# A change to a kernel

A Trainium2 kernel in raw Bass for eight cores. Each change is traced through the code before it is run; then its result is given, and at the end why.

## The inputs

From the reference program:

~~~python
D_MODEL = 1024
BATCH = 4
SEQ = 4096
DEPTH = 1
HEAD_DIM = 128
N_HEADS_DN = 4
N_HEADS_MOBA = 4
D_DN = N_HEADS_DN * HEAD_DIM
D_MOBA = N_HEADS_MOBA * HEAD_DIM
D_MIX = D_DN + D_MOBA
CONV_K = 4
DN_CHUNK = 64
MOBA_BLOCK = 256
MOBA_TOPK = 3
MOBA_Q_CHUNK = 64
ROPE_THETA = 10000.0
N_GROUPS = 4
EXPERTS_PER_GROUP = 4
N_EXPERTS = N_GROUPS * EXPERTS_PER_GROUP
TOPK_IN_GROUP = 2
D_EXPERT = 256
LN_EPS = 1e-5
RMS_EPS = 1e-6
NEG_INF = -1e30
DEEPNORM_ALPHA = (2 * DEPTH) ** 0.25
DEEPNORM_BETA = (8 * DEPTH) ** -0.25
IN_PROJ_SIZES = (D_DN, D_DN, D_DN, D_DN, N_HEADS_DN, N_HEADS_DN, D_MOBA, D_MOBA, D_MOBA)
IN_PROJ_SPLITS = tuple(sum(IN_PROJ_SIZES[:i + 1]) for i in range(len(IN_PROJ_SIZES) - 1))
D_IN_PROJ = sum(IN_PROJ_SIZES)
def setup_inputs(seed: int = 0) -> dict:
    key = jax.random.key(seed)
    ks = jax.random.split(key, 20)
    f32 = jnp.float32
    x = jax.random.normal(ks[0], (BATCH, SEQ, D_MODEL), f32)
    col_scale = np.ones((D_IN_PROJ,), np.float32)
    col_scale[2 * D_DN:3 * D_DN] = DEEPNORM_BETA
    col_scale[D_IN_PROJ - D_MOBA:] = DEEPNORM_BETA
    w_in = (jax.random.normal(ks[1], (DEPTH, D_MODEL, D_IN_PROJ), f32) * D_MODEL ** -0.5
            * jnp.asarray(col_scale))
    conv_w = jax.random.normal(ks[2], (DEPTH, CONV_K, 3 * D_DN), f32) * CONV_K ** -0.5
    a_log = jnp.log(jax.random.uniform(ks[3], (DEPTH, N_HEADS_DN), f32, minval=1.0, maxval=16.0))
    dt_bias = 1.0 + 0.1 * jax.random.normal(ks[4], (DEPTH, N_HEADS_DN), f32)
    dn_norm_w = 1.0 + 0.02 * jax.random.normal(ks[5], (DEPTH, HEAD_DIM), f32)
    w_out = jax.random.normal(ks[6], (DEPTH, D_MIX, D_MODEL), f32) * D_MIX ** -0.5 * DEEPNORM_BETA
    ln1_g = 1.0 + 0.02 * jax.random.normal(ks[7], (DEPTH, D_MODEL), f32)
    ln1_b = 0.02 * jax.random.normal(ks[8], (DEPTH, D_MODEL), f32)
    router_w1 = jax.random.normal(ks[9], (DEPTH, D_MODEL, N_GROUPS), f32) * D_MODEL ** -0.5
    router_b1 = 0.01 * jax.random.normal(ks[10], (DEPTH, N_GROUPS), f32)
    router_w2 = (jax.random.normal(ks[11], (DEPTH, N_GROUPS, D_MODEL, EXPERTS_PER_GROUP), f32)
                 * D_MODEL ** -0.5)
    router_b2 = 0.01 * jax.random.normal(ks[12], (DEPTH, N_GROUPS, EXPERTS_PER_GROUP), f32)
    expert_w_gate = (jax.random.normal(ks[13], (DEPTH, N_EXPERTS, D_MODEL, D_EXPERT), f32)
                     * D_MODEL ** -0.5)
    expert_w_up = (jax.random.normal(ks[14], (DEPTH, N_EXPERTS, D_MODEL, D_EXPERT), f32)
                   * D_MODEL ** -0.5 * DEEPNORM_BETA)
    expert_w_down = (jax.random.normal(ks[15], (DEPTH, N_EXPERTS, D_EXPERT, D_MODEL), f32)
                     * D_EXPERT ** -0.5 * DEEPNORM_BETA)
    ln2_g = 1.0 + 0.02 * jax.random.normal(ks[16], (DEPTH, D_MODEL), f32)
    ln2_b = 0.02 * jax.random.normal(ks[17], (DEPTH, D_MODEL), f32)
    return {'x': x, 'w_in': w_in, 'conv_w': conv_w, 'a_log': a_log, 'dt_bias': dt_bias,
            'dn_norm_w': dn_norm_w, 'w_out': w_out, 'ln1_g': ln1_g, 'ln1_b': ln1_b,
            'router_w1': router_w1, 'router_b1': router_b1, 'router_w2': router_w2,
            'router_b2': router_b2, 'expert_w_gate': expert_w_gate, 'expert_w_up': expert_w_up,
            'expert_w_down': expert_w_down, 'ln2_g': ln2_g, 'ln2_b': ln2_b}
~~~

## The kernel

This version passes the check below. Parts that the changes do not touch are left out, as marked.

~~~python
import contextlib
import numpy as np
import concourse.bass as bass
import concourse.mybir as mybir
from concourse.bass_utils import run_bass_kernel_spmd
AF = mybir.ActivationFunctionType
ALU = mybir.AluOpType
AX = mybir.AxisListType
F32 = mybir.dt.float32
BF16 = mybir.dt.bfloat16
D = 1024
T = 4096
TOWN = 2048
NT_OWN = TOWN // 128
# ... lines 15 to 18 left out
BIG = 30000.0
NH = 4
HD = 128
SCALE = HD ** -0.5
NBLK = 16
NTL = T // 128
# ... lines 25 to 40 left out
    C.d_ident = di('c_ident', [128, 128])
    C.d_xown = di('x_own', [TOWN, D])
    C.d_wout = di('w_out', [128, 8, D])
    C.d_ln = [di('ln%d' % i, [128, D]) for i in range(4)]
    C.d_wr = di('w_r', [128, 8, 20])
    C.d_rb = di('b_r', [128, 20])
    C.d_we = di('w_e', [NEXP * 128, 3 * 8 * DEXP])
    C.d_crt = di('c_rt', [128, 40])
    C.d_tri = di('c_tri', [128, 128])
    C.d_pad = di('c_pad', [128, D + 8])
    C.d_xT = di('xT', [NTG, 128, 8, 512])
    C.d_wsl = di('w_sl', [20, 128, 8, 128])
    C.d_wtk = di('w_tk', [2, 128, 8, 512])
    C.d_wba = di('w_ba', [128, 8, 8])
    C.d_cos = di('c_cos', [128, T])
    C.d_sin = di('c_sin', [128, T])
    C.d_prot = di('c_prot', [128, 128])
    C.d_cbias = di('c_cbias', [128, NT_OWN, NBLK])
    C.d_caus = di('c_caus', [128, 512])
    C.d_vone = di('c_vone', [128, NTL * NH])
    C.d_cw = di('c_w', [128, 12, 4])
    C.d_adt = di('a_dt', [128, 8])
    C.d_nw = di('n_w', [128, 1])
    C.d_masks = di('c_masks', [4, 128, 128])
    C.d_nmask = di('c_nmask', [128, 128])
    C.s_kn = ds('s_kn', [NBLK, 128, NH, 256])
    C.s_vc = ds('s_vc', [NBLK, 128, NH, 256])
    C.s_qn = ds('s_qn', [NBLK // 2, 128, NH, 256])
    C.s_zs = ds('s_zs', [NT_OWN, 128, 512])
    C.s_we = ds('s_we', [NEXP * 128, 3 * 8 * DEXP])
    C.s_gr = nc.dram_tensor('s_gr', [NTL * NH, 128], F32, kind="Internal").ap()
    C.s_hx = nc.dram_tensor('s_hx', [NTILE * TS, ROW], F32, kind="Internal").ap()
    C.d_out = nc.dram_tensor('out', [TOWN, D], F32, kind="ExternalOutput").ap()
# ... lines 74 to 120 left out
    same = (idx[:, None] // 64) == (idx[None, :] // 64)
# ... lines 122 to 128 left out
def host_core(inp, b, s):
# ... lines 130 to 136 left out
    half = HD // 2
# ... lines 138 to 163 left out
        for what, on in (('conv', self.conv), ('norm', self.norm), ('rope', self.rope), ('tok', self.tok), ('halo', self.halo), (kind, True)):
# ... lines 165 to 170 left out
def stage_proj(nc, C, sb, sem):
    banks = C.banks
    units = proj_units()
# ... lines 174 to 177 left out
    f2 = lambda name, shape, dt: [sb('%s%d' % (name, i), shape, dt) for i in range(2)]
# ... lines 179 to 191 left out
    kT, qT, V = C.kT, C.qT, C.V
# ... lines 193 to 506 left out
def owned(t):
    return (t // 2) % 2 == 1
def local(t):
    return (t // 4) * 2 + t % 2
def stage_mix(nc, C, sb, sem):
    banks, bank_bf = C.banks, C.bank_bf
    S, AO, H0, H1, H2, SV, SP, SO = banks
    S_bf, AO_bf, H0_bf, H2_bf, SO_bf = bank_bf[0], bank_bf[1], bank_bf[2], bank_bf[4], bank_bf[7]
    kT, qT, V, yT, bg = C.kT, C.qT, C.V, C.yT, C.bg
    NT4 = NTL * NH
    f2 = lambda name, shape, dt: [sb('%s%d' % (name, i), shape, dt) for i in range(2)]
    masks = sb('masks', [128, 4, 128], F32)
    nmask = sb('nmask', [128, 128], F32)
    adt, nA, nw = sb('adt', [128, 8], F32), sb('nA', [128, NH], F32), sb('nw', [128, 2], F32)
# ... lines 521 to 530 stand in the diff
    sp1, sp2, sp3 = (sb(n, [128, NTL, NH], F32) for n in ('sp1', 'sp2', 'sp3'))
    ex = sb('ex', [128, 4, NTL, NH], F32)
    kn = [sb('mkn%d' % i, [128, NH, 256], BF16) for i in range(3)]
    vc = [sb('mvc%d' % i, [128, NH, 256], BF16) for i in range(3)]
# ... lines 535 to 555 stand in the diff
    lq = [sem('lq%d' % i) for i in range(2)]
    c_km, c_ga, c_sp, c_be, c_gg, c_gp, c_ex, c_bw, c_sa, c_nA, c_r2, c_lr, c_br, c_q2 = (
        sem(n) for n in ('c_km', 'c_ga', 'c_sp', 'c_be', 'c_gg', 'c_gp', 'c_ex', 'c_bw', 'c_sa', 'c_nA', 'c_r2', 'c_lr', 'c_br', 'c_q2'))
    c_gt, c_gmx, c_gs, c_gb, c_bt, c_bT, c_nw, c_s0 = (sem(n) for n in ('c_gt', 'c_gmx', 'c_gs', 'c_gb', 'c_bt', 'c_bT', 'c_nw', 'c_s0'))
    p_kk, p_tr, p_b, p_qk, p_qt, p_ha, p_hb, p_hy, p_wt, c_gtr = (
        sem(n) for n in ('p_kk', 'p_tr', 'p_b', 'p_qk', 'p_qt', 'p_ha', 'p_hb', 'p_hy', 'p_wt', 'c_gtr'))
    e_dm, e_b, e_a, e_qt, e_wt, e_eg = (sem(n) for n in ('e_dm', 'e_b', 'e_a', 'e_qt', 'e_wt', 'e_eg'))
    d_a0, d_sc, d_qk, d_bb, d_y = (sem(n) for n in ('d_a0', 'd_sc', 'd_qk', 'd_bb', 'd_y'))
    g_z, g_db, g_dq, g_y1, g_qd = (sem(n) for n in ('g_z', 'g_db', 'g_dq', 'g_y1', 'g_qd'))
    s_ws, s_kv, s_o, s_yt = (sem(n) for n in ('s_ws', 's_kv', 's_o', 's_yt'))
    n_vn, n_sq, n_ln, n_rs, n_y = (sem(n) for n in ('n_vn', 'n_sq', 'n_ln', 'n_rs', 'n_y'))
    v_bf, v_32, v_rs, v_oz = (sem(n) for n in ('v_bf', 'v_32', 'v_rs', 'v_oz'))
    l_sg, l_y = sem('l_sg'), sem('l_y')
    t_sc, t_ex, t_pv, t_rc, t_yk, t_tr, t_y = (sem(n) for n in ('t_sc', 't_ex', 't_pv', 't_rc', 't_yk', 't_tr', 't_y'))
    units = attn_units()
    NU = len(units)
    ends = [i for i, (h, j, n) in enumerate(units) if n == 2 * j + 1]
# ... lines 573 to 581 stand in the diff
        return a.unsqueeze(2).to_broadcast([128, NH, 128])
    with nc.Block() as block:
        @block.tensor
        def _(pe):
            def turn(t):
                b, ts_ = t // 2, slice((t % 2) * 128, (t % 2 + 1) * 128)
# ... lines 588 to 594 left out
            def keys(t):
                K, ts_ = kn[(t // 2) % 3], slice((t % 2) * 128, (t % 2 + 1) * 128)
# ... lines 597 to 601 left out
            def prep(t, r):
                b, sl, ts_ = t // 2, t % 2, slice((t % 2) * 128, (t % 2 + 1) * 128)
                K, Q = kn[b % 3], qn[(b // 2) % 2]
# ... lines 605 to 651 left out
                elif r == 6:
                    pe.wait_ge(e_a, 5 * t + 5)
                    pe.wait_ge(d_y, 5 * t + 4)
                    for h in range(NH):
                        ins = pe.matmul(H2[:, hs(h)], lhsT=Ak[0][:, hs(h)], rhs=Yk[0][:, hs(h)], start=True, stop=True)
                    ins.then_inc(p_hy, 1)
                elif r == 7:
                    pe.wait_ge(d_y, 5 * t + 5)
                    for h in range(NH):
                        ins = pe.matmul(H0[:, hs(h)], lhsT=XW[:, hs(h)], rhs=TT[sl][:, hs(h)], start=True, stop=True)
                    ins.then_inc(p_wt, 1)
                    if t + 1 < NTL:
# ... lines 664 to 677 stand in the diff
                    m = 2 * t + c
# ... lines 679 to 708 stand in the diff
                pe.wait_ge(l_y, o + 1)
                for h in range(NH):
                    ins = pe.transpose(SO_bf[:, hs(h)], yk[o % 2][:, hs(h)], C.ident_bf[:])
                ins.then_inc(s_yt, 1)
            def scores(u):
                h, j, n = units[u]
                qs = slice(j * 256, (j + 1) * 256)
# ... lines 716 to 718 left out
                for kh in range(2):
                    ins = pe.matmul(S[:, hs(kh, 256)], lhsT=kT[:, h, n * 256 + kh * 128:n * 256 + (kh + 1) * 128], rhs=qT[:, h, qs],
                                    start=(kh == 0), stop=(kh == 1 and not masked))
# ... lines 722 to 728 stand in the diff
                h, j, n = units[u]
                g = group_of[u]
# ... lines 731 to 733 left out
                for qt in range(2):
                    for kh in range(2):
                        ins = pe.matmul(AO[:, qt * 256:qt * 256 + HD + 1], lhsT=PT[u % 3][:, kh * 256 + qt * 128:kh * 256 + (qt + 1) * 128],
                                        rhs=V[:, 2 * n + kh, h, :], start=(n == 0 and qt == 0 and kh == 0), stop=(n == 2 * j + 1 and qt == 1 and kh == 1))
                ins.then_inc(t_pv, 1)
            def attn_out(g):
                pe.wait_ge(t_yk, g + 1)
                for qt in range(2):
                    ins = pe.transpose(AO_bf[:, hs(qt)], atk[:, hs(qt)], C.ident_bf[:])
                ins.then_inc(t_tr, 1)
# ... lines 744 to 748 left out
            pe.matmul(SV[:, 0:128], lhsT=gg[:].rearrange("p t h -> p (t h)"), rhs=M1, start=True, stop=True).then_inc(c_gtr, 1)
            pe.wait_ge(c_km, 1)
            for h in range(NH):
                bk = (H1, H2)[h // 2]
                for lt in range(NT_OWN):
                    ins = pe.matmul(bk[:, (h % 2) * 256 + lt * 16:(h % 2) * 256 + (lt + 1) * 16], lhsT=qT[:, h, lt * 128:(lt + 1) * 128], rhs=kmb[:, h, :],
                                    start=True, stop=True)
            ins.then_inc(c_gt, 1)
            for i in range(2):
                if i == 0:
                    pe.wait_ge(c_gb, 1)
                for k in range(8):
                    ins = pe.transpose((S_bf, AO_bf)[i][0:64, hs(k)], gbias[:, i * 8 + k, :, :].rearrange("p h n -> p (h n)"), C.ident_bf[:])
            ins.then_inc(c_bt, 1)
            pe.wait_ge(c_bT, 1)
# ... lines 764 to 780 stand in the diff
                    pv(i - 1)
            scan_out(NTL - 1)
        @block.scalar
        def _(act):
            def decay(t):
                if t:
                    act.wait_ge(g_db, t)
                    if owned(t - 1):
                        act.wait_ge(g_dq, local(t - 1) + 1)
# ... lines 790 to 798 stand in the diff
                    act.activation(out=B0[:], in_=H0_bf[:, 0:512], func=AF.Copy)._wait_ge(p_b, t + 1).then_inc(e_b, 1)
                elif r <= 5:
                    k = r - 1
                    act.activation(out=Ak[k % 2][:], in_=H0[:], func=AF.Copy)._wait_ge(p_ha, 5 * t + k + 1).then_inc(e_a, 1)
# ... lines 803 to 809 stand in the diff
                    decay(t + 1)
            def scan(t, r):
                sl = t % 2
# ... lines 813 to 819 stand in the diff
                        act.wait_ge(n_rs, o)
                    act.wait_ge(s_o, 2 * (o + 1))
                    for h in range(NH):
                        act.activation(out=sqj[:, hs(h)], in_=SO[:, hs(h)], func=AF.Square, accum_out=oss[o % 2][:, h:h + 1]).then_inc(n_sq, 1)
                if r == 8 and owned(t):
# ... lines 825 to 828 left out
                    act.activation(out=oss[o % 2][:, 8:12], in_=oss[o % 2][:, 4:8], func=AF.Exp, scale=-0.5)._wait_ge(n_ln, o + 1).then_inc(n_rs, 1)
            def scan_out(t):
                o = local(t)
                act.activation(out=yT[:, 0:NH, o * 128:(o + 1) * 128], in_=SO_bf[:, 0:512].rearrange("p (h k) -> p h k", h=NH),
                               func=AF.Copy, scale=nw[:, 1:2])._wait_ge(s_yt, o + 1).then_inc(n_y, 1)
            def expo(u):
                if u > 2:
                    act.wait_ge(t_pv, u - 2)
                act.activation(out=PT[u % 3][:], in_=S[:], func=AF.Exp, scale=SCALE)._wait_ge(t_sc, u + 1).then_inc(t_ex, 1)
            def attn_out(g):
                h, j, n = units[ends[g]]
                act.activation(out=yT[:, 4 + h, j * 256:(j + 1) * 256], in_=AO_bf[:, 0:256], func=AF.Copy)._wait_ge(t_tr, g + 1).then_inc(t_y, 1)
            act.preload_act_table_set('natural_log_exp_and_others')
            act.wait_ge(k_const, 48)
            act.activation(out=nA[:], in_=adt[:, 0:4], func=AF.Exp).then_inc(c_nA, 1)
            act.activation(out=beta[:], in_=bg[:, :, 0:4], func=AF.Exp, scale=-1.0).then_inc(c_be, 1)
            act.activation(out=sp2[:], in_=sp2[:], func=AF.Exp)._wait_ge(c_sa, 4).then_inc(c_sp, 1)
            act.activation(out=sp2[:], in_=sp2[:], func=AF.Ln, bias=C.eps[:, 3:4])._wait_ge(c_sp, 1).then_inc(c_sp, 1)
            act.activation(out=ln_r[:], in_=C.ssk[:], func=AF.Ln, bias=C.eps[:, 1:2]).then_inc(c_lr, 1)
            act.activation(out=ln_r[:], in_=ln_r[:], func=AF.Exp, scale=-0.5)._wait_ge(c_lr, 1).then_inc(c_lr, 1)
            act.activation(out=ex[:].rearrange("p a t h -> p (a t h)"), in_=H0[:], func=AF.Exp)._wait_ge(c_gp, 1).then_inc(c_ex, 1)
            act.activation(out=Gc[:].rearrange("p t h -> p (t h)"), in_=H0[:, 0:128], func=AF.Copy).then_inc(c_gc, 1)
            act.wait_ge(c_sp, 3)
            act.activation(out=Gt[:].rearrange("p t h -> p (t h)"), in_=SV[:, 0:128], func=AF.Copy)._wait_ge(c_gtr, 1).then_inc(c_gr, 1)
# ... lines 853 to 871 stand in the diff
        @block.vector
        def _(dve):
            def scaled(t):
                sl, kt = t % 2, heads(H2_bf[:, 0:512])
                dve.tensor_tensor(out=heads(XW[:]), in0=kt, in1=cols(bw[:, t, :]), op=ALU.mult)._wait_ge(p_tr, t + 1)
                dve.tensor_tensor(out=heads(KD[sl][:]), in0=kt, in1=cols(ex[:, 1, t, :]), op=ALU.mult)
                dve.tensor_tensor(out=heads(VB[sl][:]), in0=heads(H2_bf[:, 512:1024]), in1=cols(betar[:, t, :]), op=ALU.mult).then_inc(d_sc, 1)
            def decayed(t):
                dve.wait_ge(g_db, t + 1)
                dve.tensor_tensor(out=A0[:], in0=H1[:], in1=Db[:], op=ALU.mult)._wait_ge(p_kk, t + 1).then_inc(d_a0, 1)
            def prep(t, r):
                sl, o = t % 2, local(t)
                if r == 0 and owned(t):
                    dve.wait_ge(g_dq, o + 1)
                    dve.tensor_tensor(out=QK[:], in0=H1[:], in1=DQ[:], op=ALU.mult)._wait_ge(p_qk, o + 1).then_inc(d_qk, 1)
# ... lines 887 to 901 left out
            def scan(t, r):
                if r in (2, 6):
                    m = 2 * t + (r - 2) // 4
                    dve.wait_ge(l_sg, m + 1)
                    dve.tensor_tensor(out=Sbf[:], in0=SP[:], in1=Sg[:], op=ALU.add)._wait_ge(s_kv, m + 1).then_inc(v_bf, 1)
                    dve.tensor_tensor(out=S32[:], in0=SP[:], in1=Sg[:], op=ALU.add).then_inc(v_32, 1)
                if r == 8 and owned(t):
                    o = local(t)
                    dve.tensor_tensor(out=oss[o % 2][:, 4:8], in0=oss[o % 2][:, 0:4], in1=q2[:, o, :], op=ALU.add)._wait_ge(n_sq, 4 * (o + 1)).then_inc(v_rs, 1)
                    if o:
                        dve.wait_ge(l_y, o)
                    dve.tensor_tensor(out=oz[:], in0=SO[:], in1=zs[(t // 4) % 2][:, t % 2, :], op=ALU.mult).then_inc(v_oz, 1)
            def attn_out(g):
                a = AO[:].rearrange("p (a k) -> p a k", a=2)
                dve.reciprocal(out=rec[:].unsqueeze(2), in_=a[:, :, HD:HD + 1])._wait_ge(t_pv, ends[g] + 1).then_inc(t_rc, 1)
# ... lines 917 to 924 stand in the diff
            dve.tensor_scalar(out=sp3[:], in0=sp1[:], scalar1=0.0, scalar2=None, op0=ALU.max).then_inc(c_sa, 1)
            dve.tensor_tensor(out=sp2[:], in0=sp2[:], in1=sp1[:], op=ALU.min)._wait_ge(c_sa, 2).then_inc(c_sa, 1)
            dve.tensor_scalar(out=nA[:], in0=nA[:], scalar1=-1.0, scalar2=None, op0=ALU.mult)._wait_ge(c_nA, 1).then_inc(c_nA, 1)
            dve.wait_ge(c_sa, 3)
            dve.tensor_tensor(out=sp3[:], in0=sp3[:], in1=sp2[:], op=ALU.add)._wait_ge(c_sp, 2).then_inc(c_sp, 1)
            dve.wait_ge(c_nA, 2)
            dve.tensor_tensor(out=gg[:], in0=sp3[:], in1=nA[:].unsqueeze(1).to_broadcast([128, NTL, NH]), op=ALU.mult)._wait_ge(c_sp, 3).then_inc(c_gg, 1)
            dve.tensor_scalar(out=beta[:], in0=beta[:], scalar1=1.0, scalar2=None, op0=ALU.add)._wait_ge(c_be, 1).then_inc(c_be, 1)
            dve.reciprocal(out=beta[:], in_=beta[:])._wait_ge(c_be, 2).then_inc(c_be, 1)
            dve.tensor_scalar(out=q2[:], in0=C.ssq[:], scalar1=1e-6, scalar2=128 * 128e-6, op0=ALU.add, op1=ALU.mult).then_inc(c_q2, 1)
            dve.tensor_scalar(out=beta2[:], in0=C.ssk[:], scalar1=1e-6, scalar2=None, op0=ALU.add).then_inc(c_r2, 1)
            dve.reciprocal(out=beta2[:], in_=beta2[:])._wait_ge(c_r2, 1).then_inc(c_r2, 1)
            dve.wait_ge(c_be, 3)
            dve.tensor_tensor(out=beta2[:], in0=beta2[:], in1=beta[:], op=ALU.mult)._wait_ge(c_r2, 2).then_inc(c_r2, 1)
            dve.tensor_tensor(out=betar[:], in0=ln_r[:], in1=beta[:], op=ALU.mult)._wait_ge(c_lr, 2).then_inc(c_br, 1)
            dve.wait_ge(c_r2, 3)
            dve.tensor_tensor(out=bw[:], in0=beta2[:], in1=ex[:, 0, :, :], op=ALU.mult)._wait_ge(c_ex, 1).then_inc(c_bw, 1)
            dve.wait_ge(c_gt, 1)
            for h2 in range(2):
                dve.tensor_tensor(out=gate[:, 2 * h2:2 * h2 + 2, :, :], in0=(H1, H2)[h2][:].rearrange("p (h t n) -> p h t n", h=2, n=NBLK),
                                  in1=cbias[:].unsqueeze(1).to_broadcast([128, 2, NT_OWN, NBLK]), op=ALU.add).then_inc(c_ga, 1)
            dve.wait_ge(c_ga, 2)
            for h in range(NH):
# ... lines 948 to 955 stand in the diff
            scaled(0)
            decayed(0)
            for i, (t, r) in enumerate(rounds):
                if t < NTL:
# ... lines 960 to 962 left out
                if i - 1 in ends:
                    attn_out(ends.index(i - 1))
        @block.gpsimd
        def _(pool):
            def between(t, part):
                gr = GR[t % 2]
                if part == 0:
                    if owned(t):
                        pool.wait_ge(e_eg, local(t) + 1)
                    pool.tensor_tensor(out=heads(gr[:]), in0=cols(Gc[:, t, :]), in1=heads(gr[:]), op=ALU.subtract)._wait_ge(lg[t % 2], 16 * (t // 2 + 1)).then_inc(g_z, 1)
                else:
                    pool.tensor_tensor(out=heads(gr[:]), in0=heads(gr[:]), in1=nmask[:].unsqueeze(1).to_broadcast([128, NH, 128]), op=ALU.add)._wait_ge(g_z, 2 * t + 1).then_inc(g_z, 1)
            def decay_beta(t):
                if t:
                    pool.wait_ge(d_a0, t)
                pool.tensor_tensor(out=heads(Db[:]), in0=heads(Dm[:]), in1=cols(beta2[:, t, :]), op=ALU.mult)._wait_ge(e_dm, t + 1).then_inc(g_db, 1)
            def prep(t, r):
# ... lines 980 to 989 stand in the diff
                    between(t + 1, 1)
# ... lines 991 to 998 stand in the diff
                    pool.tensor_tensor(out=heads(DQ[:]), in0=heads(Dm[:]), in1=C.ident_f[:].unsqueeze(1).to_broadcast([128, NH, 128]), op=ALU.add).then_inc(g_dq, 1)
            def scan(t, r):
                if r in (1, 3):
# ... lines 1002 to 1005 left out
                    pool.tensor_tensor(out=heads(Sg[:]), in0=heads(S32[:]), in1=cols(ex[:, 2 + c, t, :]), op=ALU.mult).then_inc(l_sg, 1)
            def scan_out(t):
# ... lines 1008 to 1011 left out
                pool.tensor_tensor(out=heads(yk[o % 2][:]), in0=heads(oz[:]), in1=cols(oss[o % 2][:, 8:12]), op=ALU.mult)._wait_ge(v_oz, o + 1).then_inc(l_y, 1)
            pool.dma_start(out=nmask[:], in_=C.d_nmask).then_inc(k_nmask, 16)
# ... lines 1014 to 1020 stand in the diff
            between(0, 0)
            between(0, 1)
            pool.wait_ge(c_r2, 3)
            decay_beta(0)
            for t, r in rounds:
                if t < NTL:
                    prep(t, r)
                if r == 0 and t > 1 and owned(t - 2):
# ... lines 1029 to 1033 left out
        def _(sp):
# ... lines 1035 to 1048 left out
            def sums(t):
                if t > 1:
                    sp.wait_ge(e_dm, t - 1)
                sp.dma_start(out=GR[t % 2][:].rearrange("p (h k) -> p h k", h=NH), in_=C.s_gr[t * NH:(t + 1) * NH, :].unsqueeze(0).to_broadcast([128, NH, 128])).then_inc(lg[t % 2], 16)
            sp.dma_start(out=masks[:], in_=C.d_masks.rearrange("m p q -> p m q")).then_inc(k_mask, 16)
# ... lines 1054 to 1056 left out
            for b in range(NBLK + 2):
# ... lines 1058 to 1064 left out
                if b < NBLK:
                    load(b)
# ... lines 1067 to 1072 stand in the diff
            sp.wait_ge(v_32, 2 * NTL)
            sp.wait_ge(e_wt, NTL)
# ... lines 1075 to 1080 stand in the diff
    sg, t1, he = f2('sg', [128, 512], F32), f2('t1', [128, 512], F32), f2('he', [128, 512], BF16)
    tri = sb('tri', [128, 128], BF16)
# ... lines 1083 to 1085 left out
    LG = sb('LG', [128, NT_OWN, 20], F32)
    r16 = lambda name, dt=F32: sb(name, [128, NT_OWN, 4], dt)
    gsub, gexp, eq, pre, oh, e0, e1, o1, o2, pe4, sl = (r16(n) for n in ('gsub', 'gexp', 'eq', 'pre', 'oh', 'e0', 'e1', 'o1', 'o2', 'pe4', 'sl'))
    ohb = r16('ohb', BF16)
    es16 = sb('es16', [128, NT_OWN, 4, 4], F32)
    r1 = lambda name: sb(name, [128, NT_OWN], F32)
    gm, em, em2, ps, gs, slot = (r1(n) for n in ('gm', 'em', 'em2', 'ps', 'gs', 'slot'))
    slot_u = sb('slot_u', [128, NT_OWN], mybir.dt.uint32)
    nt8, nt, ends, starts = sb('nt8', [128, 4, 8], F32), sb('nt', [128, 4], F32), sb('ends', [128, 4], F32), sb('starts', [128, 4], F32)
    ge3, gi, wix = sb('ge3', [128, NTILE, 3], F32), sb('gi', [128, NTILE], F32), sb('wix', [128, NTILE, 4], F32)
    wix_u = sb('wix_u', [128, NTILE, 4], mybir.dt.uint32)
    st1, mv1, sm1 = f2('st1', [128, 2, 6], F32), f2('mv1', [128, 2], F32), f2('sm1', [128, 4], F32)
    st2, mv2, sm2 = sb('st2', [128, 4, 6], F32), sb('mv2', [128, 2, 2], F32), sb('sm2', [128, 3, 2], F32)
# ... lines 1099 to 1105 stand in the diff
        wr = so('wr', [128, 8, 20], F32)
        hx = so('hx', [128, NT_OWN, ROW], F32)
    C.y_stack.close()
    hin = [sb('hin%d' % i, [128, 2, ROW], F32) for i in range(4)]
    xT = f2('exT', [128, 8, TS], BF16)
    hb = sb('ehb', [128, 2, D], BF16)
    gT = sb('egT', [4, TS], BF16)
    gbs = f2('gbs', [128, NX, TS], F32)
    W += [C.right('W%d' % i, [128, WROW], BF16) for i in (2, 3)]
# ... lines 1115 to 1121 stand in the diff
    r_v, r_z, r_ga, r_pe, r_rk, r_slot, r_gate, r_wix = (sem(n) for n in ('r_v', 'r_z', 'r_ga', 'r_pe', 'r_rk', 'r_slot', 'r_gate', 'r_wix'))
    h_out, k_g2 = sem('h_out'), sem('k_g2')
# ... lines 1124 to 1128 left out
    NT = NT_OWN
    with nc.Block() as block:
        @block.tensor
        def _(pe):
            def mix(t):
                for half in range(2):
# ... lines 1135 to 1141 stand in the diff
                pe.wait_ge(o_b, t + 1)
                if t:
# ... lines 1144 to 1148 left out
            def logits(t):
                pe.wait_ge(o_f0, t + 1)
                pe.wait_ge(o_f1, t + 1)
# ... lines 1152 to 1158 stand in the diff
                if s < NT:
                    mix(s)
# ... lines 1161 to 1165 left out
            pe.wait_ge(o_tri, 16)
# ... lines 1167 to 1300 left out
        def _(dve):
            def first_norm(t):
# ... lines 1303 to 1305 left out
                for half in range(2):
                    hs = slice(half * 512, (half + 1) * 512)
# ... lines 1308 to 1392 left out
            def second_norm(i):
                dve.wait_ge(e_dn, NX * (i + 1))
                for a in range(2):
                    for half in range(2):
                        R = hin[i % 4][:, a, half * 512:(half + 1) * 512]
                        dve.scalar_tensor_tensor(out=R, in0=R, scalar=ALPHA, in1=banks[2 * a + half][:], op0=ALU.mult, op1=ALU.add).then_inc(e_y, 1)
# ... lines 1399 to 1404 left out
            def shift2(i):
                dve.scalar_tensor_tensor(out=sm2[:, 2, :], in0=mv2[:, :, 0], scalar=-1.0, in1=sm2[:, 1, :], op0=ALU.mult, op1=ALU.mult)._wait_ge(l_rs, i + 1).then_inc(l_nb, 1)
            for k in range(NK + NX):
# ... lines 1408 to 1411 left out
                    expert(k)
                if e == 1 and i:
# ... lines 1414 to 1420 stand in the diff
                R = hx[:, t, 0:D]
                pool.tensor_tensor(out=R, in0=R, in1=g1[:], op=ALU.mult)._wait_ge(o_nrm, t + 1).then_inc(o_g, 1)
                pool.tensor_tensor(out=R, in0=R, in1=b1[:], op=ALU.add)._wait_ge(o_g, t + 1).then_inc(o_b, 1)
# ... lines 1424 to 1440 left out
            def scale(i, a):
# ... lines 1442 to 1480 left out
def build_full():
    nc = bass.Bass("TRN2", target_bir_lowering=False)
    C = Ctx()
    declare_dram(nc, C)
    with contextlib.ExitStack() as es:
        def tiles(of):
            return lambda name, shape, dt: of.enter_context(nc.sbuf_tensor(name, shape, dt))
        C.banks = [es.enter_context(nc.psum_tensor('bank%d' % i, [128, 512], F32)) for i in range(8)]
        C.bank_bf = [b[:].bitcast(BF16) for b in C.banks]
        sb = tiles(es)
        C.ident_f = sb('ident_f', [128, 128], F32)
        C.ident_bf = sb('ident_bf', [128, 128], BF16)
        C.eps = sb('epsc', [128, 4], F32)
        def stage(run, of):
            own = []
            def sem(name):
                own.append(nc.alloc_semaphore(name=name))
                return own[-1]
# ... lines 1499 to 1502 left out
        C.y_stack = es.enter_context(contextlib.ExitStack())
        with contextlib.ExitStack() as es1:
            sb1 = tiles(es1)
            C.km32 = sb1('km32', [128, NH, NBLK], F32)
            C.bg = sb1('bg', [128, NTL, 8], F32)
# ... lines 1508 to 1518 stand in the diff
            C.right = lambda name, shape, dt: es2.enter_context(nc.sbuf_tensor(name, shape, dt, side='right'))
# ... lines 1520 to 1539 left out
~~~

## The check

Each version is built for the chip and then run in the instruction-level simulator with its race detector on. The run must end, and the outputs must be finite and agree with the reference within bounds. A version can fail by a data race, a semaphore race, a deadlock, NaN or inf, wrong values, a read of memory that it has not written, or a refusal by the build. The simulator fills memory that was never written with NaN and refuses most reads of bytes that still belong to an earlier tile.

## Change 1, to the kernel above

~~~diff
--- before.py
+++ after.py
@@ -521,10 +521,10 @@
     caus = sb('caus', [128, 512], BF16)
     cbias = sb('cbias', [128, NT_OWN, NBLK], F32)
     kmb = sb('kmb', [128, NH, NBLK], BF16)
-    gate = sb('gate', [128, NH, NT_OWN, NBLK], F32)
-    gmax = sb('gmax', [128, NH, NT_OWN, 8], F32)
-    gbias = sb('gbias', [128, NT_OWN, NH, NBLK], BF16)
-    biasT = sb('biasT', [64, TOWN], BF16)
+    gate = C.wlo[:, 0:2, :].bitcast(F32).rearrange("p a (h t n) -> p (a h) t n", t=NT_OWN, n=NBLK)
+    gmax = C.wlo[:, 2, :].bitcast(F32).rearrange("p (h t n) -> p h t n", h=NH, n=8)
+    gbias = C.wlo[:, 3, :].rearrange("p (t h n) -> p t h n", h=NH, n=NBLK)
+    biasT = sb('biasT', [128, TOWN], BF16)
     betar, beta2, ln_r = (sb(n, [128, NTL, NH], F32) for n in ('betar', 'beta2', 'ln_r'))
     q2 = sb('q2', [128, NT_OWN, NH], F32)
     beta, gg, bw = sb('beta', [128, NTL, NH], F32), sb('gg', [128, NTL, NH], F32), sb('bw', [128, NTL, NH], F32)
@@ -535,21 +535,24 @@
     qn, zs = f2('mqn', [128, NH, 256], BF16), f2('mzs', [128, 2, 512], BF16)
     GR = f2('GR', [128, 512], F32)
     w512 = lambda name, dt: sb(name, [128, 512], dt)
-    Dm, Db, DQ, A0, B0, QK, EG = (w512(n, dt) for n, dt in (
-        ('Dm', F32), ('Db', F32), ('DQ', F32), ('A0', BF16), ('B0', BF16), ('QK', BF16), ('EG', BF16)))
+    Dm, Db, DQ, A0, B0, QK = (w512(n, dt) for n, dt in (
+        ('Dm', F32), ('Db', F32), ('DQ', F32), ('A0', BF16), ('B0', BF16), ('QK', BF16)))
+    EG = f2('EG', [128, 512], BF16)
     Ak, Bk, Yk = f2('Ak', [128, 512], BF16), f2('Bk', [128, 512], BF16), f2('Yk', [128, 512], BF16)
     XW = w512('XW', BF16)
-    TT, WT, KD, VB, QT, QD = (f2(n, [128, 512], BF16) for n in ('TT', 'WT', 'KD', 'VB', 'QT', 'QD'))
+    TT, KD, VB, QT = (f2(n, [128, 512], BF16) for n in ('TT', 'KD', 'VB', 'QT'))
+    WT, QD = (sb(n, [128, NH, 4, 64], BF16) for n in ('WT', 'QD'))
     vn = f2('vn', [128, 512], BF16)
     S32, Sg, Sbf = w512('S32', F32), w512('Sg', F32), w512('Sbf', BF16)
     oz, sqj, yk = w512('oz', F32), w512('sqj', BF16), f2('yk', [128, 512], BF16)
     oss = f2('oss', [128, 12], F32)
     PT = [sb('PT%d' % i, [128, 512], BF16) for i in range(3)]
     rec = sb('rec', [128, 2], F32)
-    atk = sb('atk', [128, 256], BF16)
+    atk = masks[:, 3, :].bitcast(BF16)
     M1 = masks[:, 0, :]
     Gc, Gt = sp1, sp2
     k_const, k_mask, k_nmask, k_caus = sem('k_const'), sem('k_mask'), sem('k_nmask'), sem('k_caus')
+    k_wo = sem('k_wo')
     k_we, k_pad, k_gr, c_gr, c_gc = sem('k_we'), sem('k_pad'), sem('k_gr'), sem('c_gr'), sem('c_gc')
     lg = [sem('lg%d' % i) for i in range(2)]
     ld = [sem('ld%d' % i) for i in range(3)]
@@ -573,9 +576,12 @@
     group_of = {}
     for g, e in enumerate(ends):
         group_of.update({i: g for i in range(0 if g == 0 else ends[g - 1] + 1, e + 1)})
+    FIRST_HALF = 1 + max(u for u, (h, j, n) in enumerate(units) if j < 4)
     rounds = [(t, r) for t in range(NTL + 1) for r in range(NR)]
     def hs(h, n=128):
         return slice(h * n, (h + 1) * n)
+    def chunk(a, h, c):
+        return a[:, h, 2 * c:2 * c + 2, :].rearrange("p a k -> p (a k)")
     def heads(ap):
         return ap.rearrange("p (h k) -> p h k", h=NH)
     def cols(a):
@@ -664,14 +670,16 @@
                         turn(t + 1)
                 elif t + 1 < NTL:
                     keys(t + 1)
+            def values(sl):
+                for h in range(NH):
+                    pe.matmul(SV[:, hs(h)], lhsT=TT[sl][:, hs(h)], rhs=VB[sl][:, hs(h)], start=(h == 0), stop=False)
             def scan(t, r):
                 sl, own = t % 2, owned(t)
                 if r == 0:
                     pe.wait_ge(d_y, 5 * (t + 1))
                     if t:
                         pe.wait_ge(n_vn, 2 * t)
-                    for h in range(NH):
-                        pe.matmul(SV[:, hs(h)], lhsT=TT[sl][:, hs(h)], rhs=VB[sl][:, hs(h)], start=(h == 0), stop=False)
+                    values(sl)
                     pe.wait_ge(e_wt, t + 1)
                 if r in (0, 4):
                     c = r // 4
@@ -679,30 +687,31 @@
                     if m:
                         pe.wait_ge(v_bf, m)
                     else:
-                        pe.wait_ge(c_s0, 2)
+                        pe.wait_ge(c_s0, 7)
+                    if c:
+                        values(sl)
                     for h in range(NH):
-                        ins = pe.matmul(SV[c * 64:(c + 1) * 64, hs(h)], lhsT=WT[sl][:, h * 128 + c * 64:h * 128 + (c + 1) * 64], rhs=Sbf[:, hs(h)], start=False, stop=(h == 3))
+                        ins = pe.matmul(SV[:, hs(h)], lhsT=chunk(WT, h, c), rhs=Sbf[:, hs(h)], start=False, stop=(h == 3))
                     ins.then_inc(s_ws, 1)
                 if r in (2, 6):
                     c = (r - 2) // 4
                     m = 2 * t + c
-                    rows = slice(c * 64, (c + 1) * 64)
                     if own:
                         if c == 0 and local(t):
                             pe.wait_ge(n_y, local(t))
                         if c == 0:
                             pe.wait_ge(g_qd, local(t) + 1)
                         for h in range(NH):
-                            pe.matmul(SO[rows, hs(h)], lhsT=QD[sl][:, h * 128 + c * 64:h * 128 + (c + 1) * 64], rhs=Sbf[:, hs(h)], start=(h == 0), stop=False)
+                            pe.matmul(SO[:, hs(h)], lhsT=chunk(QD, h, c), rhs=Sbf[:, hs(h)], start=(c == 0 and h == 0), stop=False)
                     pe.wait_ge(n_vn, m + 1)
                     if m:
                         pe.wait_ge(v_32, m)
                     for h in range(NH):
-                        ins = pe.matmul(SP[:, hs(h)], lhsT=KD[sl][rows, hs(h)], rhs=vn[sl][rows, hs(h)], start=True, stop=True)
+                        ins = pe.matmul(SP[:, hs(h)], lhsT=KD[sl][:, hs(h)], rhs=vn[c][:, hs(h)], start=True, stop=True)
                     ins.then_inc(s_kv, 1)
                     if own:
                         for h in range(NH):
-                            ins = pe.matmul(SO[rows, hs(h)], lhsT=QT[sl][rows, h * 128 + c * 64:h * 128 + (c + 1) * 64], rhs=vn[sl][rows, hs(h)], start=False, stop=(h == 3))
+                            ins = pe.matmul(SO[:, hs(h)], lhsT=QT[sl][:, hs(h)], rhs=vn[c][:, hs(h)], start=False, stop=(c == 1 and h == 3))
                         ins.then_inc(s_o, 1)
             def scan_out(t):
                 o = local(t)
@@ -722,7 +731,7 @@
                 if n == 2 * j + 1:
                     ins = pe.matmul(S[:], lhsT=C.ident_bf[:], rhs=caus[:], start=False, stop=True)
                 elif masked:
-                    ins = pe.matmul(S[:].rearrange("p (a q) -> p a q", a=2), lhsT=C.ident_bf[0:64, h * 16 + n:h * 16 + n + 1].to_broadcast([64, 128]), rhs=biasT[:, qs].unsqueeze(1).to_broadcast([64, 2, 256]),
+                    ins = pe.matmul(S[:].rearrange("p (a q) -> p a q", a=2), lhsT=C.ident_bf[:, h * 16 + n:h * 16 + n + 1].to_broadcast([128, 128]), rhs=biasT[:, qs].unsqueeze(1).to_broadcast([128, 2, 256]),
                                     start=False, stop=True)
                 ins.then_inc(t_sc, 1)
             def pv(u):
@@ -764,17 +773,18 @@
             pe.wait_ge(c_ex, 1)
             pe.wait_ge(c_gr, 1)
             pe.wait_ge(k_caus, 16)
+            pe.wait_ge(c_s0, 7)
             turn(0)
             keys(0)
             for i, (t, r) in enumerate(rounds):
                 if t < NTL:
                     prep(t, r)
-                if i - 2 in ends:
-                    attn_out(ends.index(i - 2))
                 if r == 1 and t > 1 and owned(t - 2):
                     scan_out(t - 2)
                 if t:
                     scan(t - 1, r)
+                if i - 2 in ends:
+                    attn_out(ends.index(i - 2))
                 if i < NU:
                     scores(i)
                 if 0 <= i - 1 < NU:
@@ -790,9 +800,9 @@
                 act.activation(out=Dm[:], in_=GR[t % 2][:], func=AF.Exp)._wait_ge(g_z, 2 * t + 2).then_inc(e_dm, 1)
             def grown(t):
                 o = local(t)
-                if o:
-                    act.wait_ge(g_qd, o)
-                act.activation(out=EG[:], in_=GR[t % 2][:], func=AF.Exp)._wait_ge(lg[t % 2], 16 * (t // 2 + 1)).then_inc(e_eg, 1)
+                if o > 1:
+                    act.wait_ge(g_qd, o - 1)
+                act.activation(out=EG[o % 2][:], in_=GR[t % 2][:], func=AF.Exp)._wait_ge(lg[t % 2], 16 * (t // 2 + 1)).then_inc(e_eg, 1)
             def prep(t, r):
                 sl, o = t % 2, local(t)
                 if r == 0:
@@ -803,7 +813,7 @@
                     if k == 0 and owned(t):
                         act.activation(out=QT[sl][:], in_=H2_bf[:, 0:512], func=AF.Copy)._wait_ge(p_qt, o + 1).then_inc(e_qt, 1)
                 elif r == 7:
-                    act.activation(out=WT[sl][:], in_=H0[:], func=AF.Copy, scale=-1.0)._wait_ge(p_wt, t + 1).then_inc(e_wt, 1)
+                    act.activation(out=WT[:, :, 0:4:3, :], in_=H0[:].rearrange("p (h a k) -> p h a k", h=NH, a=2), func=AF.Copy, scale=-1.0)._wait_ge(p_wt, t + 1).then_inc(e_wt, 1)
                 if r == 3 and t + 1 < NTL and owned(t + 1):
                     grown(t + 1)
                 if r == 6 and t + 1 < NTL:
@@ -813,7 +823,7 @@
                 if r in (0, 4):
                     c = r // 4
                     rows = slice(c * 64, (c + 1) * 64)
-                    act.activation(out=vn[sl][rows, :], in_=SV[rows, :], func=AF.Copy)._wait_ge(s_ws, 2 * t + c + 1).then_inc(n_vn, 1)
+                    act.activation(out=vn[c][rows, :], in_=SV[rows, :], func=AF.Copy)._wait_ge(s_ws, 2 * t + c + 1).then_inc(n_vn, 1)
                 if r == 7 and owned(t):
                     o = local(t)
                     if o:
@@ -853,19 +863,20 @@
             act.activation(out=kmb[:], in_=C.km32[:], func=AF.Copy, scale=1.0 / 256).then_inc(c_km, 1)
             act.activation(out=nw[:, 1:2], in_=nw[:, 0:1], func=AF.Copy, scale=float(np.sqrt(128.0))).then_inc(c_nw, 1)
             act.wait_ge(c_bt, 1)
-            act.activation(out=biasT[:, 0:1024], in_=S_bf[0:64, 0:1024], func=AF.Copy)
-            act.activation(out=biasT[:, 1024:2048], in_=AO_bf[0:64, 0:1024], func=AF.Copy).then_inc(c_bT, 1)
+            act.activation(out=biasT[0:64, 0:1024], in_=S_bf[0:64, 0:1024], func=AF.Copy)
+            act.activation(out=biasT[0:64, 1024:2048], in_=AO_bf[0:64, 0:1024], func=AF.Copy).then_inc(c_bT, 1)
             act.wait_ge(c_nw, 1)
+            act.wait_ge(c_s0, 7)
             decay(0)
             for i, (t, r) in enumerate(rounds):
                 if t < NTL:
                     prep(t, r)
-                if i - 2 in ends:
-                    attn_out(ends.index(i - 2))
                 if r == 1 and t > 1 and owned(t - 2):
                     scan_out(t - 2)
                 if t:
                     scan(t - 1, r)
+                if i - 2 in ends:
+                    attn_out(ends.index(i - 2))
                 if i < NU:
                     expo(i)
             scan_out(NTL - 1)
@@ -917,8 +928,9 @@
                 dve.wait_ge(t_rc, g + 1)
                 if g:
                     dve.wait_ge(t_tr, g)
-                dve.tensor_tensor(out=atk[:].rearrange("p (a k) -> p a k", a=2), in0=a[:, :, 0:HD], in1=rec[:].unsqueeze(2).to_broadcast([128, 2, HD]),
+                dve.tensor_tensor(out=atk.rearrange("p (a k) -> p a k", a=2), in0=a[:, :, 0:HD], in1=rec[:].unsqueeze(2).to_broadcast([128, 2, HD]),
                                   op=ALU.mult).then_inc(t_yk, 1)
+            dve.memset(biasT[64:128, :], 0.0).then_inc(c_s0, 1)
             dve.wait_ge(k_const, 48)
             dve.tensor_tensor(out=sp1[:], in0=bg[:, :, 4:8], in1=adt[:, 4:8].unsqueeze(1).to_broadcast([128, NTL, NH]), op=ALU.add).then_inc(c_sa, 1)
             dve.tensor_scalar(out=sp2[:], in0=sp1[:], scalar1=-1.0, scalar2=None, op0=ALU.mult)._wait_ge(c_sa, 1).then_inc(c_sa, 1)
@@ -948,8 +960,8 @@
                 for lt in range(NT_OWN):
                     ins = dve.max(out=gmax[:, h, lt, :], in_=gate[:, h, lt, :])
             ins.then_inc(c_gmx, 1)
-            dve.tensor_tensor(out=gate[:], in0=gate[:], in1=gmax[:, :, :, 2:3].to_broadcast([128, NH, NT_OWN, NBLK]), op=ALU.is_ge)._wait_ge(c_gmx, 1).then_inc(c_gs, 1)
-            dve.tensor_scalar(out=gbias[:], in0=gate[:].rearrange("p h t n -> p t h n"), scalar1=-1.0, scalar2=BIG, op0=ALU.add, op1=ALU.mult)._wait_ge(c_gs, 1).then_inc(c_gb, 1)
+            dve.tensor_tensor(out=gate, in0=gate, in1=gmax[:, :, :, 2:3].to_broadcast([128, NH, NT_OWN, NBLK]), op=ALU.is_ge)._wait_ge(c_gmx, 1).then_inc(c_gs, 1)
+            dve.tensor_scalar(out=gbias, in0=gate.rearrange("p h t n -> p t h n"), scalar1=-1.0, scalar2=BIG, op0=ALU.add, op1=ALU.mult)._wait_ge(c_gs, 1).then_inc(c_gb, 1)
             dve.wait_ge(c_bw, 1)
             dve.wait_ge(c_br, 1)
             dve.wait_ge(c_q2, 1)
@@ -980,10 +992,6 @@
                 o = local(t)
                 if r == 1:
                     pool.tensor_tensor(out=heads(Yk[0][:]), in0=C.ident_bf[:].unsqueeze(1).to_broadcast([128, NH, 128]), in1=heads(B0[:]), op=ALU.subtract)._wait_ge(e_b, t + 1).then_inc(g_y1, 1)
-                elif r == 2 and owned(t):
-                    b, ts_ = t // 2, slice((t % 2) * 128, (t % 2 + 1) * 128)
-                    pool.wait_ge(lq[(b // 2) % 2], 32 * (b // 4 + 1))
-                    pool.tensor_tensor(out=heads(QD[t % 2][:]), in0=heads(EG[:]), in1=qn[(b // 2) % 2][:, :, ts_], op=ALU.mult)._wait_ge(e_eg, o + 1).then_inc(g_qd, 1)
                 elif r == 4 and t + 1 < NTL:
                     between(t + 1, 0)
                 elif r == 5 and t + 1 < NTL:
@@ -991,8 +999,19 @@
                 elif r == 6 and t % 2 == 0:
                     e = t // 2
                     pool.dma_start(out=C.s_we[e * 128:(e + 1) * 128, :], in_=C.d_we[e * 128:(e + 1) * 128, :]).then_inc(k_we, 16)
-                elif r == 7 and t + 1 < NTL:
-                    decay_beta(t + 1)
+                elif r == 6 and t > 16:
+                    c = (t - 17) // 2
+                    pool.dma_start(out=(qT if c < 4 else C.wlo)[:, c % 4, 0:D], in_=C.d_wout[:, c, :])._wait_ge(t_sc, FIRST_HALF).then_inc(k_wo, 16)
+                elif r == 7:
+                    if t + 1 < NTL:
+                        decay_beta(t + 1)
+                    if owned(t):
+                        b, ts_ = t // 2, slice((t % 2) * 128, (t % 2 + 1) * 128)
+                        pool.wait_ge(lq[(b // 2) % 2], 32 * (b // 4 + 1))
+                        if o:
+                            pool.wait_ge(s_o, 2 * o)
+                        pool.tensor_tensor(out=QD[:, :, 0:4:3, :], in0=EG[o % 2][:].rearrange("p (h a k) -> p h a k", h=NH, a=2),
+                                           in1=qn[(b // 2) % 2][:, :, ts_].rearrange("p h (a k) -> p h a k", a=2), op=ALU.mult)._wait_ge(e_eg, o + 1).then_inc(g_qd, 1)
                 elif r == 8 and t + 1 < NTL and owned(t + 1):
                     if local(t + 1):
                         pool.wait_ge(d_qk, local(t + 1))
@@ -1014,7 +1033,11 @@
             pool.dma_start(out=caus[:], in_=C.d_caus).then_inc(k_caus, 16)
             pool.memset(S32[:], 0.0).then_inc(c_s0, 1)
             pool.memset(Sbf[:], 0.0).then_inc(c_s0, 1)
-            pool.wait_ge(c_s0, 2)
+            pool.memset(WT[:], 0.0).then_inc(c_s0, 1)
+            pool.memset(QD[:], 0.0).then_inc(c_s0, 1)
+            pool.memset(vn[0][:], 0.0).then_inc(c_s0, 1)
+            pool.memset(vn[1][:], 0.0).then_inc(c_s0, 1)
+            pool.wait_ge(c_s0, 7)
             pool.wait_ge(k_nmask, 16)
             pool.wait_ge(c_gc, 1)
             pool.wait_ge(c_ex, 1)
@@ -1067,6 +1090,7 @@
                 if 3 <= b < 3 + NTILE:
                     sp.dma_start(out=C.s_hx[(b - 3) * TS:(b - 2) * TS, :].rearrange("(a p) k -> p a k", p=128), in_=C.d_pad.unsqueeze(1).to_broadcast([128, 2, ROW])).then_inc(k_pad, 16)
             sp.wait_ge(k_we, 16 * NEXP)
+            sp.wait_ge(k_wo, 16 * 8)
             sp.wait_ge(k_pad, 16 * NTILE)
             sp.wait_ge(n_y, NT_OWN)
             sp.wait_ge(t_y, len(ends))
@@ -1075,6 +1099,7 @@
 def stage_tail(nc, C, sb, sem):
     banks, bank_bf = C.banks, C.bank_bf
     yT = C.yT
+    wout = [(C.qT if c < 4 else C.wlo)[:, c % 4, 0:D] for c in range(8)]
     g2, b2 = sb('g2', [128, D], F32), sb('b2', [128, D], F32)
     W = [sb('W%d' % i, [128, WROW], BF16) for i in range(2)]
     f2 = lambda name, shape, dt: [sb('%s%d' % (name, i), shape, dt) for i in range(2)]
@@ -1099,7 +1124,6 @@
     tix = f2('tix', [128, 2], mybir.dt.uint32)
     with contextlib.ExitStack() as part:
         so = lambda name, shape, dt: part.enter_context(nc.sbuf_tensor(name, shape, dt))
-        wout = so('wout', [128, 8, D], BF16)
         xt = [so('xt%d' % i, [128, D], F32) for i in range(3)]
         h32T = [so('h32T%d' % i, [128, 8, 128], F32) for i in range(2)]
         g1, b1 = so('g1', [128, D], F32), so('b1', [128, D], F32)
@@ -1115,7 +1139,7 @@
     W += [sb('W%d' % i, [128, WROW], BF16) for i in (4, 5)]
     NW = len(W)
     thr, iota, etab, tokid = crt[:, 0:8], crt[:, 8:19], crt[:, 19:23], crt[:, 23:39]
-    o_w, o_tri, o_c = sem('o_w'), sem('o_tri'), sem('o_c')
+    o_tri, o_c = sem('o_tri'), sem('o_c')
     o_x = [sem('o_x%d' % i) for i in range(3)]
     o_mix, o_res, o_st, o_ag, o_ln, o_rs, o_nb, o_nrm, o_g, o_b, o_fp, o_f0, o_f1, o_lg, o_tok = (
         sem(n) for n in ('o_mix', 'o_res', 'o_st', 'o_ag', 'o_ln', 'o_rs', 'o_nb', 'o_nrm', 'o_g', 'o_b', 'o_fp', 'o_f0', 'o_f1', 'o_lg', 'o_tok'))
@@ -1135,7 +1159,7 @@
                     if t > 1:
                         pe.wait_ge(o_res, 2 * (t - 2) + half + 1)
                     for c in range(8):
-                        ins = pe.matmul(banks[2 * (t % 2) + half][:], lhsT=yT[:, c, t * 128:(t + 1) * 128], rhs=wout[:, c, half * 512:(half + 1) * 512],
+                        ins = pe.matmul(banks[2 * (t % 2) + half][:], lhsT=yT[:, c, t * 128:(t + 1) * 128], rhs=wout[c][:, half * 512:(half + 1) * 512],
                                         start=(c == 0), stop=(c == 7))
                     ins.then_inc(o_mix, 1)
             def turn(t):
@@ -1152,7 +1176,6 @@
                 for c in range(8):
                     ins = pe.matmul(banks[6][:, t * 20:(t + 1) * 20], lhsT=h32T[t % 2][:, c, :], rhs=wr[:, c, :], start=(c == 0), stop=(c == 7))
                 ins.then_inc(o_lg, 1)
-            pe.wait_ge(o_w, 16)
             for s in range(NT + 3):
                 if s == 2:
                     pe.wait_ge(o_c, 80)
@@ -1414,7 +1437,6 @@
                     shift2(i - 1)
         @block.gpsimd
         def _(pool):
-            pool.dma_start(out=wout[:], in_=C.d_wout, max_dma_last_dim=8192).then_inc(o_w, 16)
             pool.dma_start(out=tri[:], in_=C.d_tri).then_inc(o_tri, 16)
             pool.wait_ge(o_c, 80)
             for t in range(NT):
@@ -1508,11 +1530,12 @@
             C.ssk = sb1('ssk', [128, NTL, NH], F32)
             C.ssq = sb1('ssq', [128, NT_OWN, NH], F32)
             C.kT = sb1('kT', [128, NH, T], BF16)
-            C.qT = sb1('qT', [128, NH, TOWN], BF16)
+            C.qT = C.y_stack.enter_context(nc.sbuf_tensor('qT', [128, NH, TOWN], BF16, side='right'))
             C.V = sb1('V', [128, NTL, NH, HD + 1], BF16)
             with contextlib.ExitStack() as esp:
                 stage(lambda sem, sb: stage_proj(nc, C, sb, sem), tiles(esp))
             C.yT = C.y_stack.enter_context(nc.sbuf_tensor('yT', [128, 8, TOWN], BF16, side='right'))
+            C.wlo = C.y_stack.enter_context(nc.sbuf_tensor('wlo', [128, 4, D], BF16, side='right'))
             with contextlib.ExitStack() as esm:
                 stage(lambda sem, sb: stage_mix(nc, C, sb, sem), tiles(esm))
         with contextlib.ExitStack() as es2:
~~~

### Trace

1. Hunks, in order.
- `gate`, `gmax`, `gbias` become views of a new `C.wlo`. `biasT` grows to 128 partitions.
- `EG` is doubled. `WT`, `QD` become single `[128, NH, 4, 64]` tiles. `atk` aliases `masks[:, 3, :]`. `k_wo` is new.
- `FIRST_HALF`, `chunk` and `values` are added.
- PE scan: full-partition matmuls, `values(sl)` repeated at r=4, `c_s0` waits raised to 7. The bias matmul has K=128. `attn_out` follows `scan` on PE and ACT.
- ACT: `grown` waits one owned tile later, `WT` is written strided, `vn` is indexed by chunk, and `c_s0` is awaited.
- DVE: a `biasT` memset. Pool: `QD` moves from r=2 to r=7, eight `wout` loads go into `qT` and `wlo`, and four memsets are added.
- SP waits `k_wo`. The tail drops its `wout` tile and `o_w`.
- `qT` and `wlo` join `y_stack` on the right.

2. Do the views fit? `wlo[:, 0:2, :]` is 2048 bf16, or 1024 F32, as `(a h) t n` = 4·16·16. Plane 2 is 512 F32 = 4·16·8. Plane 3 is 1024 bf16 = 16·4·16. All match exactly and do not overlap. `masks[:, 3, :]` is 128 F32 = 256 bf16, the size of `atk`.

3. Who reads `masks` plane 3 before `atk` overwrites it? The prologue matmuls are partly left out. DVE writes `atk` only after `t_pv` of the first group, which PE increments after its prologue. The Trainium skill's TensorE page says matmuls start and complete in program order, so earlier PE readers are done. A later reader is not printed.

4. Space in the mix stage, bytes per partition.
- Outer tiles: 784 (idents, eps), 2048 (km32, bg, ssk, ssq), kT 32768, qT 16384, V 33024, yT 32768, wlo 8192. Sum 125968.
- Mix: masks, nmask, adt, nA, nw 2616; caus, cbias, kmb 2176; biasT 4096; betar through sp3 4864; ex 2048; kn, vc 12288; qn, zs 8192; GR 4096; Dm, Db, DQ 6144; A0, B0, QK 3072; EG 2048; Ak, Bk, Yk 6144; XW 1024; TT, KD, VB, QT 8192; WT, QD 4096; vn 2048; S32, Sg, Sbf 5120; oz, sqj, yk 5120; oss 96; PT 3072; rec 8. Sum 86560.
- Total 212528 against about 212,800. It fits by about 300 bytes, and rounding the few tiny tiles to 32 bytes costs about 112. A separate 512-byte `atk` would not have fitted.
- The tail holds about 203.7 KB in its `part` phase from the printed tiles, leaving about 9 KB for the few left-out ones.

5. `c_s0`: DVE gives 1; Pool gives `S32`, `Sbf`, `WT`, `QD`, `vn[0]`, `vn[1]`, so 7 in all. No unbounded wait is printed before any of these memsets, so the waits for 7 on PE, ACT and Pool can be met. All printed waits take the full total, so two incrementing engines leave no ambiguity.

6. Is the zero-padded algebra right? `WT[:, :, 0:4:3, :]` writes slots 0 and 3. `chunk(WT, h, 0)` is slot 0 plus zero slot 1; `chunk(WT, h, 1)` is zero slot 2 plus slot 3. So chunk 0 adds zero to rows 64–127, and chunk 1 adds zero to rows 0–63. `vn[c]` is written only on its own 64 rows, the others staying zero from the memset, so full-K `KD` and `QT` products take only chunk c. `QT` must also be block-diagonal. `DQ` is `Dm` plus identity, and the same `Dm` feeds `A0`, hence `TT`, already used as a full 128×128 operand. The `same` mask by 64 fits this.

7. Accumulation. At r=4 `values` starts again at h=0, clearing bank `SV`, then overwrites all four heads before `WT` chunk 1 adds. ACT's read of rows 0–63 must be over: PE waited `n_vn >= 2t+1` at r=2. `SO` starts only at `c == 0 and h == 0`; chunk 1 adds to live bits. The transposes of `scan_out` into that bank come at r=1 of the period, or after the loop, never between r=2 and r=6. The r=2 wait on `n_y` covers ACT's copy.

8. `values` reads `VB[sl]` later than before. `scaled` overwrites that slot behind `p_tr`, whose `turn(t + 1)` PE issues at r=7, after the r=4 read and the r=6 `KD` read. Closed by PE order.

9. Is single `WT` safe? ACT writes at r=7 behind `p_wt`, a PE matmul issued after r=4 of `scan(t-1)`. The next reader waits `e_wt >= t+1`. `vn[0]` is rewritten after `s_ws` 2t+1, which PE issues after `scan(t-1, 2)` and `scan(t-1, 6)`. `vn[1]` follows likewise from 2t+2.

10. `QD` at r=7. For t=2, o=0: no `s_o` wait. For t=3, o=1: `s_o >= 2`, completed by PE at r=6 of period 3 in `scan(2, 6)`, whose inputs come from earlier rounds. PE reads it in period 4 after `g_qd >= 2`. For t=31, o=15: `s_o >= 30`, reached at r=6 of that period. No cycle appears. The operands have three free dimensions on Pool, and both inputs are SBUF.

11. `EG[o % 2]`: `grown(6)`, o=2, waits `g_qd >= 1`, reached in period 2. `grown(3)` needs none, so `between(3, 0)` in period 2 does not hang on `e_eg >= 2`. The SP reload of `qn` lies in left-out lines; whether its wait covers the later Pool read cannot be read here.

12. Weight loads: t=17, 19, …, 31 give c=0…7, total 128 = `16 * 8` awaited by SP. The first four overwrite `qT[:, c, 0:1024]`, exactly the queries j=0…3. The wait `t_sc >= FIRST_HALF` covers all their score reads. Can Pool hang there? With 288 units, an order by j gives `FIRST_HALF` = 80, reached in round 79, well before Pool's round 159. An order by head would give 236 and a hang, as PE at t=18 needs Pool. `attn_units` is left out, so the order stays unread; the name `FIRST_HALF` agrees with order by j. The `wlo` loads come after PE's `gbias` transposes, which precede those scores. If the source is F32 the load casts, which Pool DMA may do.

13. `attn_out` after `scan`: PE does scan, transpose, scores, pv; ACT does scan, copy, expo. The ACT scan waits refer to ACT's own earlier instructions, to PE work now issued before the transposes, to DVE's scan of that round, ahead of DVE's own `attn_out`, or to Pool's `scan_out` of an earlier tile. No cycle.

14. Tail. PE loses its `o_w` wait; SP's `k_wo` wait before the stage ends stands in, beside the waits for `yT`. After `y_stack.close()`, W2 and W3 (24576 bytes) cover `qT` and part of `yT`, all read by the same `mix` matmuls that guarded `yT`. On the left the `part` tiles that followed `wout` slide 16384 bytes: `hin[3]`, `exT`, `hb` now lie over `hx`. `hin` is gathered from `s_hx`, so it needs all `hx` scatters finished first; `exT` and `hb` derive from `hin`. W4 and W5 lay within `hx` before and still do.

15. Bias matmul: identity columns below 64 are zero on rows 64–127, where `biasT` holds the DVE zeros. PE waits for them through `c_s0`.

16. No printed line gives a fault. The riskiest access is the load over `qT`, closed by `_wait_ge(t_sc, FIRST_HALF)`, a wait that is met in time provided the unit order is by j; next is the margin of about 300 bytes. The forecast is a pass, with a hang at that wait the leading alternative.

Verdict before the run: it passes the check (chance of passing: 80 in 100).

### Result

The version passed the check. It also gave the right result on a Trainium2 chip.

## Why change 1 passed

A near version failed with a data race:

~~~text
RaceCondition: Serialization hazard (Pool instruction with Q7 core 4 writing SBUF partitions 64-79 then Pool instruction with Q7 core 0 writing SBUF partitions 64-79): the earlier instruction is Pool instruction #330 and engine Pool is only synchronized with Pool instructions through #326 when the current instruction issues; two Q7 cores both reading, or both writing, the same 16 SBUF partitions at the same time can corrupt data and hang the Pool engine (seen on trn2 hardware). Make the Pool engine wait for the earlier instruction's completion before it issues the current one.
Earlier instruction:
[cut]
~~~

From that version to this one:

~~~diff
--- before.py
+++ after.py
@@ -671,4 +671,7 @@
                 elif t + 1 < NTL:
                     keys(t + 1)
+            def values(sl):
+                for h in range(NH):
+                    pe.matmul(SV[:, hs(h)], lhsT=TT[sl][:, hs(h)], rhs=VB[sl][:, hs(h)], start=(h == 0), stop=False)
             def scan(t, r):
                 sl, own = t % 2, owned(t)
@@ -677,6 +680,5 @@
                     if t:
                         pe.wait_ge(n_vn, 2 * t)
-                    for h in range(NH):
-                        pe.matmul(SV[:, hs(h)], lhsT=TT[sl][:, hs(h)], rhs=VB[sl][:, hs(h)], start=(h == 0), stop=False)
+                    values(sl)
                     pe.wait_ge(e_wt, t + 1)
                 if r in (0, 4):
@@ -687,6 +689,8 @@
                     else:
                         pe.wait_ge(c_s0, 7)
+                    if c:
+                        values(sl)
                     for h in range(NH):
-                        ins = pe.matmul(SV[:, hs(h)], lhsT=chunk(WT, h, c), rhs=Sbf[:, hs(h)], start=False, stop=(c == 1 and h == 3))
+                        ins = pe.matmul(SV[:, hs(h)], lhsT=chunk(WT, h, c), rhs=Sbf[:, hs(h)], start=False, stop=(h == 3))
                     ins.then_inc(s_ws, 1)
                 if r in (2, 6):
@@ -927,4 +931,5 @@
                 dve.tensor_tensor(out=atk.rearrange("p (a k) -> p a k", a=2), in0=a[:, :, 0:HD], in1=rec[:].unsqueeze(2).to_broadcast([128, 2, HD]),
                                   op=ALU.mult).then_inc(t_yk, 1)
+            dve.memset(biasT[64:128, :], 0.0).then_inc(c_s0, 1)
             dve.wait_ge(k_const, 48)
             dve.tensor_tensor(out=sp1[:], in0=bg[:, :, 4:8], in1=adt[:, 4:8].unsqueeze(1).to_broadcast([128, NTL, NH]), op=ALU.add).then_inc(c_sa, 1)
@@ -1029,5 +1034,4 @@
             pool.memset(S32[:], 0.0).then_inc(c_s0, 1)
             pool.memset(Sbf[:], 0.0).then_inc(c_s0, 1)
-            pool.memset(biasT[64:128, :], 0.0).then_inc(c_s0, 1)
             pool.memset(WT[:], 0.0).then_inc(c_s0, 1)
             pool.memset(QD[:], 0.0).then_inc(c_s0, 1)
~~~

The change adds zero-filling of whole tiles before the loops, and the easiest place to break was the half-partition one: `biasT[64:128, :]` must be written for the bias matmul over all 128 partitions. The passing version clears it on the Vector engine with `dve.memset(biasT[64:128, :], 0.0).then_inc(c_s0, 1)`.

The near version issued it on Pool, as `pool.memset(biasT[64:128, :], 0.0)`, directly between memsets that start at partition 0. Pool's cores are counted from the operand's start partition, as the message shows by giving partitions 64-79 to core 4 in one instruction and to core 0 in the next. So core 0 of the `biasT` memset writes partitions 64-79, where core 4 of a full-height Pool instruction may still be writing, and Pool issued the second with no wait for the first. The cut text does not name the pair. The later one is the `biasT` memset: it is the only printed Pool instruction that starts at partition 64, and the only Pool instruction that the repair removes. The earlier one is likely `pool.memset(Sbf[:], 0.0)`, which stands just before it. The different buffers do not help; the partitions are shared.

With that line on DVE, the neighbouring Pool memsets all start at partition 0 and cover 128 partitions, so each partition group stays with one core. The count is still 7: DVE gives 1, Pool 6.

The near version also lacked the second `values(sl)`; the message does not concern it.

The trace in hindsight. The forecast was right. No single step decided it; the trace ended on "No printed line gives a fault". Step 5 counted the seven increments correctly but treated the DVE memset only as a count, and step 15 only as a source of zeros. Neither tested why it stands on DVE, the point where the near version broke.

Step 5's "All printed waits take the full total" holds on recount: the two waits on PE and the one each on ACT and Pool all use 7.

The pass settles the doubts left open in step 12 (order of `attn_units`) and step 11 (the `qn` reload) for the run. Steps 3, 6 and 14 also leaned on left-out lines, as did the tail's figure in step 4. The sum of step 4 recounts from printed lines as 212528, which leaves a margin of about 300 bytes.

To carry over. When a change adds a Pool compute instruction on operands that start above partition 0, check the Pool instructions next to it: if another start makes a different core touch the same 16 partitions with no wait between, move it to another engine or order it.
